# A change to a kernel

A Trainium2 kernel in Tile. Each change is traced through the code before it is run; then its result is given, and at the end why.

## The inputs

From the reference program:

~~~python
D_MODEL = 1024
BATCH = 1
SEQ = 1024
DEPTH = 1
ATTN_WIDTH = 512
N_HEADS = 8
HEAD_DIM = 64
N_KV_GROUPS = 2
HEADS_PER_GROUP = N_HEADS // N_KV_GROUPS
KV_WIDTH = N_KV_GROUPS * HEAD_DIM
CMP_LEN = 32
CMP_STRIDE = 16
CMP_HIDDEN = 256
SEL_BLOCK = 64
SEL_TOPN = 16
WINDOW = 512
Q_BLOCK = 64
N_BRANCH = 3
ROPE_THETA = 10000.0
SSM_WIDTH = D_MODEL - ATTN_WIDTH
SSM_GROUP = 16
SSM_GROUPS = SSM_WIDTH // SSM_GROUP
SSM_STATE = 64
SSM_CHUNK = 128
DT_MIN = 1e-3
DT_MAX = 1e-1
EPS = 1e-6
IN_WIDTH = ATTN_WIDTH + 6 * KV_WIDTH + ATTN_WIDTH + N_BRANCH * N_HEADS + 2 * SSM_WIDTH
kernel_name = "hymba_nsa_s5_hybrid"
~~~

## The kernel

This version passes the check below. Parts that the changes do not touch are left out, as marked.

~~~python
import math
from contextlib import ExitStack, contextmanager
import ml_dtypes
import numpy as np
import concourse.bass as bass
import concourse.tile as tile
from concourse import mybir
from concourse._compat import with_exitstack
F32 = mybir.dt.float32
F32R = mybir.dt.float32r
BF = mybir.dt.bfloat16
F16 = mybir.dt.float16
I32 = mybir.dt.int32
AF = mybir.ActivationFunctionType
OP = mybir.AluOpType
AX = mybir.AxisListType
T = 1024
D = 1024
NT = 8
EPS = 1e-6
NEG = -1.0e30
P15 = 32768.0
ORD = """
xb1 sc1 sc0 xl_0 sq3 sq0 sq1 sq2 xb2 rstd0 xrow ma0 xb0 ma5 mb0 xo0 mb1 xo2 xl_1 sq4 sq7 xo5 kvaw0 sq5 lb xo4 xo1 xo3
mg mc0 sq6 h00 rstd1 xsc xp0 mb6 mb3 ma1 xp3 mb2 kva0 mc1 xp6 xp7 xp1 ma2 ma3 mc2 kvaw1 xo6 xo7 eo xp4 mb5 kvaw4 kvaw5
mc3 h01 tb kvaw2 mc5 h10 kva1 h20 xp2 kva2 cU1 xp5 h30 mb4 cU0 ma7 h11 h21 kvaw3 kvaw6 ll h31 ma4 h50 mb7 mc7 pu mc4
h40 u0m u1m ma6 mc6 s5l u2m u3m h61 h70 h71 kva3 kva4 kva5 h60 kva6 kvaw7 kva7 h41 u4m h51 u5m s5p tabf kpa0 kpa1
kpan0 u6m u7m kvb0 kvb1 kpan1 cKC u0 sw prep0 kvb2 kvb3 xl0 kpat1 kvb4 kpat0 cu2 tab0 prep1 kvb5 mats0 scan0 kvb6 kvb7
mats1 kpb0 kpb1 kpbn0 u1 cu3 tab1 u2 kpbn1 xl1 mod0 qaw0 out0 u3 prep2 scan1 tab2 kpbt1 out1 cVC cmpk cmpv kpbt0 xl2
mod1 mod2 qaw1 qaw2 qaw3 mats2 qaw4 hidk qaw5 cok mod3 qa0 qa1 qa2 mod4 qaw6 qaw7 qa3 tab3 qa4 qa5 prep3 mod5 mod6 qa6
qa7 qp0 qp1 qpn0 qs0 qpn1 hidv tq xl3 qw0 scan2 qs1 gw mats3 cz0 qr0 qb0 qb1 cov scan3 scalev cmpK qb2 qb3 qb4 qb5
z0_0 cz2 z0_1 out2 mod7 gates g2 qt00 qb6 qb7 qpb0 cz1 qpb1 modf z0_2 qt01 z0_3 qpbn0 qpbn1 qsb1 z0_4 z0_5 z0_6 z0_7
out3 kt qsb0 ca0 ha00 z1_0 ha01 hs01 hb00 hc00 z1_1 z1_2 qw1 qr1 hb01 ct0 ha02 z1_3 hc01 z1_4 ha03 hs03 hb02 hb03 ha04
cz3 z1_5 hc02 ha05 hs05 hb04 hb05 z1_6 z1_7 yp00 z2_0 qt10 hc03 hc04 ha06 ha07 hc05 z2_1 z2_2 z2_3 z2_4 ub00 qt11 ub01
hs07 hb06 ha10 ca1 hb07 cz4 ha11 z2_5 hs11 hb10 z2_6 hc06 hc07 z2_7 hc10 ub02 ub03 qw2 yp01 z3_0 z3_1 hb11 qr2 ct1
ha12 ha13 hs13 hb12 hb13 hc11 hc12 ub04 ub05 z3_2 z3_3 ha14 ub06 ha15 cz5 hc13 hs15 hb14 z3_4 z3_5 ub07 z3_6 z3_7 qt20
z4_0 ha16 ha17 ub10 z4_1 hb15 hs17 yp02 hc14 z4_2 z4_3 hc15 hb16 ca2 ha20 hb17 ub11 ub12 hc16 qt21 cz6 z4_4 z4_5 z4_6
ha21 hs21 ha22 hb20 z4_7 yp03 z5_0 yp10 hc17 ub13 ub14 hb21 ub15 z5_1 qw3 hc20 qr3 z5_2 ha23 hs23 hb22 hc21 z5_3 ub16
cz7 z5_4 z5_5 ha24 hb23 ha25 hs25 hb24 ct2 hc22 z5_6 z5_7 hc23 hc24 yp11 z6_0 ub17 ha26 z6_1 qt30 z6_2 z6_3 hb25 z6_4
# ... lines 40 to 50 stand in the diff
ha46 ao51 ha47 hs47 hb46 ao50 ao00 hc44 hb47 hc45 hc46 ub40 ub41 ub42 ub43 ub44 ub45 ub46 hc47 ub47
""".split()
FLG = dict(
    cw1280="d", cw1408="d", cw1536="d", cw1664="d", cw1816="d", cw1944="d", cw2072="d", cw2200="d", cw2328="d",
    cw2456="d", cw512="d", cw640="d", h00="p", h01="d", h10="p", h11="d", h20="p", h21="p", h30="p", h31="d", h40="d",
    h41="d", h50="p", h51="d", h60="d", h61="p", h70="p", h71="d", kw0="p", kw1="p", kw2="d", kw3="d", kw4="d", kw5="d",
    kw6="p", kw7="d", prep0="d", prep1="p", prep2="p", prep3="d", pw0="d", pw1="d", pw2="d", pw3="d", qw0="d", qw1="d",
    qw2="d", qw3="d", qw4="d", qw5="d", qw6="d", qw7="d", sq0="d", sq1="a", sq2="a", sq3="d", sq4="d", sq5="d", sq6="a",
    sq7="a", tab0="d", tab1="d", tab2="d", tab3="p", tabf="d")
N4, N2, F2 = 16, 12, 6
SMB = 11
OA, OB = [0, 1, 2, 3], [7, 6, 5, 4]
O_Q, O_KC, O_VC, O_KV, O_ZA, O_G, O_U, O_ZS = 0, 512, 640, 768, 1280, 1792, 1816, 2328
def f32(ap):
    return ap.bitcast(F32)
@with_exitstack
def hymba(ctx: ExitStack, tc: tile.TileContext, t, out, dbg=None):
    nc = tc.nc
    pe, act, dve, pool, sp = nc.tensor, nc.scalar, nc.vector, nc.gpsimd, nc.sync
    dbg = dbg or {}
    DQ = {"y": {"p": pool, "s": sp, "a": act}[FLG.get("y", "p")]}
    const = ctx.enter_context(tc.tile_pool(name="const", bufs=1))
    dram = ctx.enter_context(tc.tile_pool(name="dram", bufs=1, space=bass.MemoryType.DRAM))
    pools = {}
    def open_pool(name, bufs, side):
        pools[name] = g = tc.tile_pool(name=name, bufs=bufs, side=side, reuse_waits="tile")
        return g.__enter__()
    def close_pool(name):
        pools.pop(name).__exit__(None, None, None)
    cur = {"w4": N4, "w2": N2}
    def w4(shape, dt, name):
        return cur["pool"].tile(shape, dt, name=name, tag="w4", bufs=cur["w4"])
    def w2(shape, dt, name):
        return cur["pool"].tile(shape, dt, name=name, tag="w2", bufs=cur["w2"])
    def f2(shape, dt, name):
        return (cur["f2"].tile(shape, dt, name=name, tag="f2", bufs=F2) if "f2" in cur else w2(shape, dt, name))
    def ws(shape, dt, name, bufs=2):
        return cur["pool"].tile(shape, dt, name=name, bufs=bufs)
    psum = {}
    def open_psum(name, S, mm, pv, qt):
        pools[name] = g = tc.tile_pool(name=name, space=bass.MemoryType.PSUM, reuse_waits="tile")
        psum["pool"], psum["S"], psum["mm"], psum["pv"], psum["qt"] = g.__enter__(), S, mm, pv, qt
    def pst(n, name, tag):
        return psum["pool"].tile([128, n], F32, name=name, tag=tag, bufs=psum[tag])
    def pss(name):
# ... lines 96 to 104 left out
    def dma(o, i, c="a"):
        QUEUE.get(c, sp).dma_start(o, i)
    def load(name, shape, src, dt=F32):
        x = const.tile(shape, dt, name=name)
        dma(x[:], src)
        return x
    def stt(o, a, s, b, o0, o1, **kw):
        dve.scalar_tensor_tensor(out=o, in0=a, scalar=s, in1=b, op0=o0, op1=o1, **kw)
    def tt(e, o, a, b, op):
        e.tensor_tensor(out=o, in0=a, in1=b, op=op)
# ... lines 115 to 119 left out
    def rsqrt(y, v, n):
        r = ws([128, 32], F32, "rsq", 1)[:, :n]
        ts(dve, y.bitcast(I32), v.bitcast(I32), -0.5, 1597463007.0, OP.mult, OP.add)
        for _ in range(3):
            stt(r, y, -0.5, y, OP.mult, OP.mult)
            tt(dve, r, r, v, OP.mult)
            stt(y, r, 1.5, y, OP.add, OP.mult)
    def halves(k):
        return slice(512 * k, 512 * k + 512)
# ... lines 129 to 142 left out
    xr = t["x"].rearrange("(a p) d -> p a d", p=128)
# ... lines 144 to 146 left out
    cr = w4([1, 1024], F32, "cr")
    dma(cr[:], t["c"].rearrange("(a d) -> a d", a=1))
    ident = load("ident", [128, 128], t["ident"])
    def x_load(hf):
        for i in range(4 * hf, 4 * hf + 4):
            dma(xt[hf][:, i % 4, :], xr[:, i, :])
# ... lines 153 to 156 left out
    def split_w(hi, lo, raw, low_on):
        act.copy(hi, raw)
        tt(low_on, lo, raw, f32(hi), OP.subtract)
    def fetch_w(hi, lo, src):
        pool.dma_start(hi, src)
        act.activation(lo, f32(hi), AF.Copy, scale=-1.0)
        pool.dma_start(lo, src, accum_op=OP.add)
    sc = w4([128, 1024], F32, "sc")
    ones = w2([1, 128], F32, "ones")
    dve.memset(ones[:], 1.0)
    def sc_half(n):
        pcb = ppv("pcb")
        pe.matmul(pcb[:], ones[:], cr[:, halves(n)], start=True, stop=True)
        act.activation(sc[:, halves(n)], pcb[:], AF.Tanh, scale=0.5)
        stt(sc[:, halves(n)], sc[:, halves(n)], 1.0, pcb[:], OP.add, OP.mult)
    macc = const.tile([128, 24], F32, name="macc")
    mod = const.tile([128, 24], F32, name="mod")
    def mod_chunk(j):
        w = w4([128, 1024], F32, "wada")
        dma(w[:], t["w_adaT"][j * 128:(j + 1) * 128, :], "m")
        stt(w[:], w[:], 1.0, sc[:], OP.mult, OP.mult, accum_out=macc[:, j:j + 1])
    ss = const.tile([128, NT], F32, name="ss")
    rstd = const.tile([128, NT], F32, name="rstd")
    def x_squares(i, on):
        sq = w4([128, 1024], F32, "sq")
        xi = xt[i // 4][:, i % 4, :]
        if on is act:
            act.activation(sq[:], xi, AF.Square, accum_out=ss[:, i:i + 1])
        else:
            stt(sq[:], xi, 1.0, xi, OP.mult, OP.mult, accum_out=ss[:, i:i + 1])
# ... lines 187 to 201 left out
    def x_row():
# ... lines 203 to 205 left out
        rb = w2([128, 512], F32, "rb")
        act.copy(rb[:], pr[:])
# ... lines 208 to 215 left out
    def x_out2(k):
        o, p = x_block(1, k, ppv("ptr")[:])
        act.copy(o, p)
    hhi = [hp.tile([128, 4, 1024], F32R, name=f"hhi{i}") for i in range(2)]
    hlo = [hp.tile([128, 4, 1024], F32R, name=f"hlo{i}") for i in range(2)]
    def H(k, lo=False):
        return (hlo if lo else hhi)[k // 4][:, k % 4, :]
# ... lines 223 to 225 left out
    def mod_gains():
        ts(dve, hng[:, 0], ng[:], 0.5, None, OP.mult)
        stt(hng[:, 1], bada[:, 8:16], 1.0, ng[:], OP.add, OP.mult)
# ... lines 229 to 231 left out
    def h_chunk(k, half, low_on):
        hf = w2([128, 512], F32, "hf")
        hi = H(k)[:, halves(half)]
        for o in (hi, hf[:]):
            act.activation(o.rearrange("p (i j) -> p i j", i=4), xt[half][:, :, k * 128:(k + 1) * 128], AF.Identity,
                           scale=gs[:, k:k + 1], bias=sh[:, k:k + 1])
        lo = H(k, True)[:, halves(half)]
        if low_on is None:
            act.activation(lo, f32(hi), AF.Copy, scale=-1.0)
            pool.dma_start(lo, hf[:], accum_op=OP.add)
        else:
            tt(low_on, lo, hf[:], f32(hi), OP.subtract)
    class TProj:
        def __init__(s, off, tiles, other=None, low_on=pool):
# ... lines 246 to 249 left out
        def weights(s, k):
            w = w4([128, 2, 512], F32R, "wsp")
            s.w[k] = w
            if s.low_on is None:
                fetch_w(w[:, 0, :], w[:, 1, :], winr[:, k, s.off:s.off + 512])
                return
            raw = w2([128, 512], F32, "wraw")
            dma(raw[:], winr[:, k, s.off:s.off + 512], "p")
            split_w(w[:, 0, :], w[:, 1, :], raw[:], s.low_on)
        def mms(s, k):
            if k == 0:
                s.p = [pss("ptp") for _ in range(2)]
            w = s.w.pop(k) if s.last else s.w[k]
            for n, i in enumerate(s.tiles):
                p = s.p[n // 2][:, halves(n % 2)]
# ... lines 265 to 269 left out
    def c_weights(off):
        hi = w4([128, 8, 128], F32R, "wh1")
        lo = w4([128, 8, 128], F32R, "wl1")
        cw[off] = hi, lo
        on = FLG.get('cw%d' % off, 'd')
        if on == 't':
            fetch_w(hi[:], lo[:], winr[:, :, off:off + 128])
            return
        raw = w4([128, 8, 128], F32, "wr1")
        dma(raw[:], winr[:, :, off:off + 128], "c")
        split_w(hi[:], lo[:], raw[:], {'p': pool, 'd': dve}[on])
    def c_mms(p, w, half, k):
        hi, lo = w
        for w, l in ((hi, False), (lo, False), (hi, True)):
            pe.matmul(p[:], w[:, k, :], H(k, l)[:, halves(half)], start=(k == 0 and w is hi and not l),
                      stop=(k == 7 and l))
    def c_proj(off, evac):
        w = cw.pop(off)
        for half in range(2):
            p = pmm("pcp")
            for k in range(8):
                c_mms(p, w, half, k)
            evac(p, half)
    def tables():
        cs = w2([128, 2, 8, 32], F32, "cs")
        for n, x in enumerate(("cos", "sin")):
            dma(cs[:, n], t[x])
        g = const.tile([128, 4, 64], F32, name="gains")
        dma(g[:].rearrange("p a d -> p (a d)"), t["gains"].partition_broadcast(128))
        for h in range(2):
            dma(gq8[64 * h:64 * h + 64, :], t["gains"][0:64].rearrange("(d a) -> d a", a=1))
# ... lines 301 to 309 left out
    def head_squares(s1, p, n):
        sqh = w4([128, 16, 64], F32, "sqh")
# ... lines 312 to 318 left out
    def rope(o, a, tab):
        cb_ = w4([128, 2, 512], F32, "ropeb")
# ... lines 321 to 328 left out
        for h, op in ((0, OP.subtract), (1, OP.add)):
# ... lines 330 to 334 left out
    def square_sum(o, x, shape):
        junk = w4(shape, F32, "junk")
        act.activation(junk[:], x, AF.Square, accum_out=o)
    def scale_values():
# ... lines 339 to 345 left out
        ts(dve, v[:, 1:2], v[:, 1:2], MAG, None, OP.subtract)
# ... lines 347 to 350 left out
        for n in range(3):
            if n < 2:
                vr = w4([128, 16, 64], F32, "VR")
# ... lines 354 to 357 left out
                stt(dst[:, :, 64:128], src, s_, dst[:, :, 0:64], OP.mult, OP.subtract)
                continue
            for g in range(2):
# ... lines 361 to 363 left out
                stt(dst[:, 64:128], src, v[gs_, 2:3], dst[:, 0:64], OP.mult, OP.subtract)
    def kv_post(p, i, s1, half):
        pr = p[:].rearrange("p (t b s g d) -> p (t b) s g d", t=2, b=2, s=2, g=2)
        kk = w2([128, 4, 2, 64], F32, "kk")
        act.copy(kk[:], pr[:, :, 0])
        act.copy(V32[:, i:i + 2].rearrange("p t (b g) d -> p (t b) (g d)", g=2),
# ... lines 370 to 372 left out
        head_squares(s1[:, 8 * half:8 * half + 8], kk[:].rearrange("p m g d -> p (m g) d"), 8)
        return lambda r1: kv_norm(kk, i, r1[:, 8 * half:8 * half + 8])
    def kv_norm(kk, i, r1):
        k8 = kk[:].rearrange("p m g d -> p (m g) d")
        tt(dve, k8, k8, r1[:, :, None].to_broadcast([128, 8, 64]), OP.mult)
        kr = w4([128, 8, 2, 64], F32, "kr")
        for j in range(2):
            kj = kk[:, 2 * j:2 * j + 2]
            tt(dve, kj, kj, gains[:, 1:3, None, :].to_broadcast([128, 2, 2, 64]), OP.mult)
        rope(kr, k8, lambda k: cs[:, k, i:i + 2, None, :])
        def part2():
            kh = w4([128, 4, 256], F32R, "kh")
            for j in range(2):
# ... lines 386 to 389 left out
                ks = kh[:, :, 128 * j:128 * j + 128]
                act.copy(ks, pt4)
                tt(dve, ks[64:128], pt4[64:128], f32(ks[64:128]), OP.subtract)
            dma(kTd[:, :, i * 128:i * 128 + 256], f32(kh[:]), "k")
        return part2
    qd = [dram.tile([128, 2, 512], F32, name=f"qd{i}") for i in range(4)]
    def q_post(p, i, s1, half):
        head_squares(s1[:, 16 * half:16 * half + 16], p[:].rearrange("p (h d) -> p h d", d=64), 16)
        return lambda r1: q_norm(p, i, r1[:, 16 * half:16 * half + 16])
    def q_norm(p, i, r1):
        qn = w4([128, 2, 4, 2, 64], F32, "qn")
# ... lines 401 to 404 left out
        return lambda: dma(qd[i // 2][:].rearrange("p a d -> p (a d)"), qn[:].rearrange("p t j g d -> p (t j g d)"), "q")
    def post(key, proj, n, i0, part, width):
        if n == 0:
            st[key] = [ws([128, 32], F32, "s1", 1), [], None]
        st[key][1].append(part(proj.p[n], i0 + 2 * n, st[key][0], n))
    def post2(key, n, width):
        s1, parts, r1 = st[key]
        if r1 is None:
            st[key][2] = r1 = head_rstd(s1[:, :2 * width], 2 * width)
        st[f"{key}{n}"] = parts[n](r1)
    gcol = const.tile([128, 8, 24], F32, name="gcol")
    def gate_weights():
        raw = w4([128, 8, 24], F32, "graw")
        w = w4([128, 8, 48], F32R, "gw")
        dma(raw[:], winr[:, :, O_G:O_G + 24], "w")
        split_w(w[:, :, 0:24], w[:, :, 24:48], raw[:], pool)
        return w
    def gates(w):
        gsb = w4([128, 1024], F32, "gsb")
        for half in range(2):
            p = pmm("pg")
            for k in range(8):
                for l in (False, True):
                    pe.matmul(p[:48, :], w[:, k, :], H(k, l)[:, halves(half)], start=(k == 0 and not l),
                              stop=(k == 7 and l))
            act.copy(gsb[:48, halves(half)], p[:48, :])
        def part2():
            pt = ppv("pgt")
            for i in range(NT):
                pe.transpose(pt[:, i * 48:(i + 1) * 48], gsb[:48, i * 128:(i + 1) * 128], ident[:48, :48])
            p3 = pt[:, :384].rearrange("p (a c) -> p a c", c=48)
            act.copy(gcol[:], p3[:, :, 0:24])
# ... lines 437 to 445 left out
    def exp_parts(x, w):
        xc, n, r, q, n1, n2 = (sm(w) for _ in range(6))
        ts(dve, xc, x, -160.0, 160.0, OP.max, OP.min)
        ts(dve, n, xc, 1.4426950408889634, MAG, OP.mult, OP.add)
        ts(dve, n, n, MAG, None, OP.subtract)
        stt(r, n, -0.693359375, xc, OP.mult, OP.add)
        stt(r, n, 2.12194440e-4, r, OP.mult, OP.add)
# ... lines 453 to 458 left out
        ts(dve, n1, n1, MAG, None, OP.subtract)
        tt(dve, n2, n, n1, OP.subtract)
# ... lines 461 to 464 left out
    def exp_full(o, x, w=16):
        n1, n2, q = exp_parts(x, w)
        stt(o, q, 1.0, n1, OP.add, OP.mult)
        tt(dve, o, o, n2, OP.mult)
        return n1, n2, q
    def reduce_2pi(o, x):
        k = sm()
        ts(dve, k, x, 0.15915494309189535, MAG, OP.mult, OP.add)
        ts(dve, k, k, MAG, None, OP.subtract)
        stt(o, k, -6.28125, x, OP.mult, OP.add)
        stt(o, k, -1.9350051879882812e-3, o, OP.mult, OP.add)
        stt(o, k, -3.0199159819567e-7, o, OP.mult, OP.add)
    def sincos(s, c, sh_, r, w):
# ... lines 478 to 485 left out
        stt(s, s, 1.0, y, OP.add, OP.mult)
# ... lines 487 to 497 left out
    def cmul(ore, oim, ar, ai, br, bi, t1, t2, e=dve):
        tt(e, t1, ar, br, OP.mult)
        tt(e, t2, ai, bi, OP.mult)
        tt(e, ore, t1, t2, OP.subtract)
# ... lines 502 to 506 left out
    def s5_loads():
        sp_ = const.tile([128, 3, 16], F32, name="s5p")
        raw = w2([128, 512], F32, "s5b")
        bc = w4([128, 1024], F32, "s5c")
        dma(sp_[:], t["s5_a"], "s")
        dma(raw[:], t["s5_bc"][:, 0:2, :].rearrange("p a n -> p (a n)"), "s")
        dma(bc[:, 0:512], t["s5_bc"][:, 2:4, :].rearrange("p a n -> p (a n)"), "s")
        par["in"] = sp_, raw, bc
    def s5_params():
        sp_, raw, bc = par.pop("in")
        ts(pool, bc[:, 256:512], bc[:, 256:512], -1.0, 0.0, OP.mult, OP.add)
        are, aim, ldt = sp_[:, 0, :], sp_[:, 1, :], sp_[:, 2, :]
# ... lines 519 to 525 left out
        (xre, x8), (thr, th8r), (rho1, r8), (sn, s8), (cs_, c8), (shf, _) = ((x_[:, k, :], x_[:, k + 1, :])
# ... lines 527 to 538 left out
        stt(emx, tn, -1.0, emx, OP.add, OP.add)
# ... lines 540 to 547 left out
        stt(w1, w1, -2.0, emx, OP.mult, OP.add)
# ... lines 549 to 551 left out
        d4, d5, d6, lre, lim, fre, fim = (sm() for _ in range(7))
        dve.reciprocal(d4, w2_)
        tt(dve, lre, are, d4, OP.mult)
        stt(lim, aim, -1.0, d4, OP.mult, OP.mult)
        cmul(fre, fim, w1, P[:, 1, :, 1], lre, lim, d5, d6)
        ta, tb = w2([128, 512], F32, "ta"), w2([128, 512], F32, "tb")
# ... lines 558 to 567 left out
    def u_job(s, ready=None):
        U = w4([128, 8, 128], F32, "U")
        def evac(p, half):
            act.copy(U[:, :, 64 * half:64 * half + 64].rearrange("p i j -> p j i"),
                     p[:].rearrange("p (j i) -> p j i", i=8))
        if ready:
            for half in range(2):
                evac(ready[half], half)
        else:
            c_proj(O_U + 128 * s, evac)
        dma(ud[s][:], U[:], "u")
    def s5_first(e):
        first = w4([128, 2, 16, 32], F32, "s5f")
        turn = par["x"][:, 0:6, :].rearrange("p (k m) r -> p k m r", k=2)
        par["tab"] = first, turn
        ta, tb = w2([128, 512], F32, "ta"), w2([128, 512], F32, "tb")
# ... lines 584 to 595 left out
    class S5:
        def __init__(o, s):
            o.s = s
        def prep(o):
            s, P = o.s, par["P"]
            o.BD = w2([128, 2, 4, 64], F32, "BD")
# ... lines 602 to 607 left out
            W = s4([128, 2, 512], F32, "s5W", 1)
            CA = s4([128, 2, 4, 8, 16], F32, "s5CA", 1 - s % 2)
# ... lines 610 to 612 left out
            ta, tb, tc_, td = (w2([128, 512], F32, n) for n in ("ta", "tb", "tc_", "td"))
# ... lines 614 to 616 left out
            pe_ = {'p': pool, 'd': dve}[FLG.get('prep%d' % s, 'p')]
# ... lines 618 to 622 left out
            tt(pe_, o.CA[1], a1, a2, OP.subtract)
            pw_ = {'p': pool, 'd': dve}[FLG.get('pw%d' % s, 'd')]
            cmul(W4[0], W4[1], pb(0, 0), pb(1, 0), xb("bbr"), xb("bbi"), v4_(tc_[:]), v4_(td[:]), pw_)
        def tables(o, e=pool):
            pr = slice(4 * o.s, 4 * o.s + 4)
            first, turn = par["tab"]
            tab = w4([128, 2, 4, 128], F32, "s5tab")
            o.tab = tab[:, 0], tab[:, 1]
            t5 = tab[:].rearrange("p k r (a b) -> p k r a b", a=4)
            act.copy(t5[:, :, :, 0, :], first[:, :, pr, :])
            bf = lambda k: first[:, k, pr, None, :].to_broadcast([128, 4, 3, 32])
            bt = lambda k: turn[:, k, :, pr].rearrange("p m r -> p r m")[:, :, :, None].to_broadcast([128, 4, 3, 32])
            ta, tb = (w2([128, 512], F32, n)[:, :384].rearrange("p (r a b) -> p r a b", r=4, a=3) for n in ("ta", "tb"))
            cmul(t5[:, 0, :, 1:4, :], t5[:, 1, :, 1:4, :], bf(0), bf(1), bt(0), bt(1), ta, tb, e)
        def mats(o):
            o.Tm = s4([128, 8, 128], F32, "s5T", 1 - o.s % 2)
            o.Bm = s4([128, 8, 128], F32, "s5B", 0)
            pool.memset(o.Tm[:], 0.0)
            Kt = w4([16, 8, 128], F32, "Kt")
# ... lines 642 to 650 left out
            for h in range(2):
                act.copy(Kt[:, h:8:2, :], pk[32 * h:32 * h + 16, :].rearrange("p (g m) -> p g m", g=4))
            for k in range(8):
                dma(o.Tm[16 * (7 - k):16 * (8 - k), :, 16 * k:128], Kt[:, :, 0:128 - 16 * k], "t")
            for k in range(2):
# ... lines 656 to 658 left out
                act.copy(o.Bm[:, :, 64 * k:64 * k + 64], pw[:].rearrange("p (g n) -> p g n", n=64))
            up, dn = slice(0, 64), slice(64, 128)
            hold = w2([128, 512], F32, "hold")
            fl = lambda x: x.rearrange("p r i c -> p (r i c)")
            act.copy(hold[dn], fl(o.CA[0])[dn])
            act.copy(fl(o.CA[0])[dn], fl(o.CA[1])[up])
            act.copy(fl(o.CA[1])[up], hold[dn])
        def xload(o):
            o.X = s4([128, 8, 128], F32, "s5X", 1 - o.s % 2)
            udr = ud[o.s][:].rearrange("(g c) i j -> c i g j", c=16)
            for k in range(8):
                dma(o.X[16 * (7 - k):16 * (8 - k)], udr[:, k], "x")
        def scan(o):
            vv = []
            rho = w2([128, 4, 128], F32, "rho")
            act.copy(rho[:], par["r8"][:, 4 * o.s:4 * o.s + 4, None].to_broadcast([128, 4, 128]))
            dve.memset(rho[:, :, 0:1], 0.0)
            rho = rho[:].rearrange("p r j -> p (r j)")
            zw = w4([128, 2, 512], F32, "zw")
            z = [zw[:, 0], zw[:, 1]] + [w2([128, 512], F32, "z")[:] for _ in range(3)]
            z3 = [x.rearrange("p (r j) -> p r j", r=4) for x in z]
            for g2 in range(2):
# ... lines 681 to 684 left out
                for k in range(2):
                    act.copy(z[k][64 * g2:64 * g2 + 64], pvv[64 * k:64 * k + 64, :])
# ... lines 687 to 692 left out
            tt(dve, z[3], z[3], z[0], OP.subtract)
# ... lines 694 to 700 left out
            tt(dve, z[2][up], z[2][up], z[3][up], OP.subtract)
            tt(dve, z[3][up], z[2][dn], z[3][dn], OP.subtract)
# ... lines 703 to 705 left out
        def out(o):
            for h in range(2):
# ... lines 708 to 712 left out
                Y = w2([128, 4, 128], F32, "Y")
                act.copy(Y[:], py[:].rearrange("p (g j) -> p g j", g=4))
                ydr = yd[o.s][:].rearrange("(r h c) i j -> h r i c j", c=16, h=2)[h]
                for r in range(4):
                    dma(ydr[r], Y[:, r], "y")
# ... lines 718 to 723 left out
    def cmp_job(off, nm):
        G = [w4([128, 8, 2, 64], F32, "G") for _ in range(2)]
        pos = ws([128, 16], F32, "pos")
        dma(pos[:], t["pos_" + nm], "w")
# ... lines 728 to 730 left out
        def evac(p, half):
            for g in range(2):
                for jj in range(2):
                    src = p[64 * g:64 * g + 64, :].rearrange("p (n i) -> p i n", i=16)[:, jj:16:2, :]
                    e = act.copy
                    gsl = slice(64 * jj, 64 * jj + 64)
                    n0 = 32 * half
# ... lines 738 to 743 left out
    def cmp_hidden(b, nm):
# ... lines 745 to 747 left out
        dma(w2s[:], t["w2_" + nm].rearrange("(k p) n -> p k n", p=128), "w")
        ph = ppv("ph")
        for k in range(16):
            if k % 2 == 0:
                w1 = w2([128, 2, 256], F32, "w1s")
                dma(w1[:], w1r[:, k:k + 2, :], "w")
# ... lines 754 to 760 left out
        hx = w2([128, 2, 128], F32, "hx")
        hy = w2([128, 2, 128], F32, "hy")
# ... lines 763 to 769 left out
        stt(f(hy), f(hy), 1.0, f(hx), OP.add, OP.mult)
        HID[nm] = hy, w2s
    def cmp_out(b, nm):
# ... lines 773 to 776 left out
        act.copy(kvc[:, b, :], pc[:, :64])
    def cmp_k():
        pool.memset(kcT[:], 0.0)
        kcn = w2([128, 2, 64], F32, "kcn")
# ... lines 781 to 783 left out
        for a in range(2):
            stt(kcn[:, a, :], kvc[:, 0, :], r1[:, 0:1], gains[:, 3, :], OP.mult, OP.mult)
        pt = ppv("pkct")
        pe.transpose(pt[:, :128], kcn[:].rearrange("p a d -> p (a d)"), ident[:])
        for g in range(2):
            sl = slice(64 * g, 64 * g + 64)
            act.copy(kcT[sl, sl], pt[sl, sl])
    zad = dram.tile([128, 4, 1024], F32, name="zad")
    zsd = [dram.tile([128, 8, 128], F32, name=f"zsd{s}") for s in range(4)]
    def z_pieces(s, ssm):
        off = (O_ZS if ssm else O_ZA) + 128 * s
        hold = {}
        def piece(n):
            half, q4 = n // 4, n % 4
            if n == 0:
                hold["w"] = cw.pop(off)
                hold["z"] = w4([128, 1024], F32, "zz")
# ... lines 801 to 803 left out
            for k in (2 * q4, 2 * q4 + 1):
                c_mms(p, hold["w"], half, k)
            if q4 < 3:
                return
            th_ = w2([128, 512], F32, "zth")
            act.activation(th_[:], p[:], AF.Tanh, scale=0.5)
            if ssm:
                o = z_[:].rearrange("p (i j) -> p j i", i=8)[:, 64 * half:64 * half + 64, :]
                f = lambda x: x.rearrange("p (j i) -> p j i", i=8)
                stt(o, f(th_[:]), 1.0, f(p[:]), OP.add, OP.mult)
            else:
                stt(z_[:, halves(half)], th_[:], 1.0, p[:], OP.add, OP.mult)
            if half:
                dma((zsd[s][:].rearrange("p i j -> p (i j)") if ssm else zad[:, s, :]), z_[:], "z")
# ... lines 818 to 826 left out
    M = {}
    def late_loads():
        for x, n in ((dsk, "ssm_d"), (glb, "glu_b"), (cmask, "cmask"), (dmask, "dmask")):
            dma(x[:], t[n])
        ts(dve, glb[:], glb[:], 0.5, None, OP.mult)
        dve.tensor_copy(identb[:], ident[:])
    def y_prep(hf, s):
        if (s, hf) == (0, 0):
            M["y"] = {}
        if hf == 0:
            M["y"][s] = s4([128, 2, 512], F32, "y", 0)
        u_ = f2([128, 512], F32, "pu_")
        y_ = f2([128, 512], F32, "py_")
        sel = lambda d: d[s][:, 4 * hf:4 * hf + 4, :].rearrange("p i j -> p (i j)")
        dma(u_[:], sel(ud), "e")
        dma(y_[:], sel(yd), "e")
        stt(y_[:], u_[:], dsk[:, s:s + 1], y_[:], OP.mult, OP.add)
        act.activation(u_[:], y_[:], AF.Square, scale=math.sqrt(0.044715))
        stt(u_[:], u_[:], 1.0, y_[:], OP.add, OP.mult)
        act.activation(u_[:], u_[:], AF.Tanh, scale=math.sqrt(2.0 / math.pi))
        stt(M["y"][s][:, hf], u_[:], 1.0, y_[:], OP.add, OP.mult)
    def glu_load():
        M["glw"] = []
        for k in range(4):
            w = w2([128, 512], F32, "glw")
            dma(w[:], t["glu_w"][128 * k:128 * k + 128, :], "g")
            M["glw"].append(w)
    def glu(hf, m):
        y, glw = M["y"], M["glw"]
        p = pmm("pglu")
        for k in range(4):
            pe.matmul(p[:], glw[k][:, 128 * m:128 * m + 128], y[k][:, hf], start=k == 0, stop=k == 3)
        tg = f2([128, 512], F32, "tg")
        act.activation(tg[:], p[:], AF.Tanh, scale=0.25, bias=glb[:, m:m + 1])
        zz = f2([128, 512], F32, "zz")
        dma(zz[:], zsd[m][:, 4 * hf:4 * hf + 4, :].rearrange("p i j -> p (i j)"), "G")
        stt(tg[:], tg[:], 1.0, y[m][:, hf], OP.add, OP.mult)
        v = lambda x: x[:].rearrange("p (i t j) -> p i t j", i=4, t=8)
        o = M["ps"][:, :, 128 * m:128 * m + 128].rearrange("p t (j i) -> p i t j", i=8)[:, 4 * hf:4 * hf + 4]
        tt(dve, o, v(tg), v(zz), OP.mult)
    def gate_row():
        M["gate"] = gate = cur["f2"].tile([128, 1024], F32, name="gate")
        for h in range(2):
            p = pmm("pgate")
            for n in range(4):
                j = 16 + 4 * h + n
# ... lines 873 to 898 stand in the diff
        dma(qw[:].rearrange("p h d -> p (h d)"), qd[i // 2][:, i % 2, :], "Q")
        Q[i] = {"w": qw}
    def q_rope(i):
        qr = w4([128, 8, 2, 64], F32, "qr")
        rope(qr, Q[i]["w"][:], lambda k: rq[:, k, i:i + 1, None, :])
        Q[i]["r"] = qr
    def q_trans(i, g):
        qr = Q[i]["r"]
        pt = pqt("pqr")
        for j in range(4):
            pe.transpose(pt[:, j * 128:(j + 1) * 128], qr[:, 2 * j + g].rearrange("p a d -> p (a d)"), ident[:])
        qh = w2([128, 4, 128], F32R, "qh")
        ql = w2([128, 4, 128], F32R, "ql")
        fl = lambda x: x[:].rearrange("p a b -> p (a b)")
        act.activation(fl(qh), pt[:], AF.Copy, scale=0.125)
        stt(fl(ql), pt[:], 0.125, f32(fl(qh)), OP.mult, OP.subtract)
        Q[i][g] = qh, ql
    def cmp_attn(i):
        qw = Q[i].pop("w")
        qc = w2([128, 4, 128], F32, "qc")
        pt = pqt("pqc")
        for j in range(4):
            pe.transpose(pt[:, j * 128:(j + 1) * 128], qw[:, 2 * j:2 * j + 2].rearrange("p g d -> p (g d)"), ident[:])
        act.activation(qc[:].rearrange("p a b -> p (a b)"), pt[:], AF.Copy, scale=gq8[:, 0:1])
        pS = pqt("pc4")
        for j in range(4):
            pe.matmul(pS[:, j * 128:(j + 1) * 128], qc[:, j, :], kcT[:], start=j == 0, stop=False, skip_group_check=True)
        pe.matmul(pS[:], identb[:], cmask[:, i, None, :].to_broadcast([128, 8, 64]), start=False, stop=True,
                  skip_group_check=True)
        p8 = pS[:].rearrange("p (a n) -> p a n", a=8)
        Sc = w2([128, 8, 64], F32, "Sc")
        mc = ws([128, 8], F32, "mc")
        dve.tensor_reduce(out=mc[:], in_=p8, axis=AX.X, op=OP.max)
        ts(dve, mc[:], mc[:], -1.0e29, None, OP.max)
        tt(dve, Sc[:], p8, mc[:, :, None].to_broadcast([128, 8, 64]), OP.subtract)
        act.activation(Sc[:], Sc[:], AF.Exp)
        lc = ws([128, 8], F32, "lc")
        dve.tensor_reduce(out=lc[:], in_=Sc[:], axis=AX.X, op=OP.add)
        ts(dve, lc[:], lc[:], 1e-30, None, OP.max)
        dve.reciprocal(lc[:], lc[:])
        gi = gcol[:, i, :].rearrange("p (g j b) -> p b j g", g=2, b=3)
        tt(dve, lc[:].rearrange("p (j g) -> p j g", g=2), lc[:].rearrange("p (j g) -> p j g", g=2), gi[:, 0], OP.mult)
        tt(pool, Sc[:], Sc[:], lc[:, :, None].to_broadcast([128, 8, 64]), OP.mult)
        hl = w2([128, 2, 512], F16, "hlc")
        Scf = Sc[:].rearrange("p a n -> p (a n)")
        act.copy(hl[:, 0], Scf)
        tt(pool, hl[:, 1], Scf, hl[:, 0], OP.subtract)
        Q[i]["hl"] = hl
    def cmp_trans(i):
        PTc = w2([128, 8, 128], F16, "PTc")
        sp.dma_start_transpose(PTc[:], Q[i].pop("hl")[:].rearrange("p a n -> p (a n)"))
        Q[i]["c"] = PTc
    PTS, UA = {}, {}
    ad = [dram.tile([128, 512], F32, name=f"ad{i}") for i in range(NT)]
    def wide(i, br, n, dt, name):
        if i < 4:
            if br == 0:
                M[name] = w4([128, n], dt, name)
            return M[name][:, br * n // 2:(br + 1) * n // 2]
        return w4([128, n], dt, name)[:]
    def head_a(i, h):
        g, j = h // 4, h % 4
        qh, ql = Q[i][g]
        if h % 2 == 0:
            M["st", i, h // 2] = ws([128, 3, 4], F32, "st", 4)
        st4 = M["st", i, h // 2]
# ... lines 965 to 973 left out
        def scores(br):
            _, nk, k0 = us[br]
# ... lines 976 to 992 left out
        for br in range(2):
            if i >= 4:
                us.append((pss("S"), i + 1 - br * k1, br * k1))
# ... lines 996 to 999 left out
        for br, (R, nk, k0) in enumerate(us):
# ... lines 1001 to 1005 left out
        UA[i, h] = [st4[:, 2, 2 * (h % 2) + br:2 * (h % 2) + br + 1] for br in range(2)], us, M.get("pp")
    def head_s(i, h):
        st = M.pop(("st", i, h // 2))
# ... lines 1009 to 1011 left out
    def head_b(i, h):
        st, us, _ = UA[i, h]
        hls = []
        for br, (pp, nk, k0) in enumerate(us):
# ... lines 1016 to 1018 left out
            hls.append(hl)
        UA[i, h] = st, us, hls, M.get("hl")
    def head_c(i, h):
        st, us, hls, hl2 = UA.pop((i, h))
        for br, (pp, nk, k0) in enumerate(us):
            W = nk * 128
            hl = hls[br]
            stt(hl[:, W:2 * W], pp[:, :W], st[br], hl[:, :W], OP.mult, OP.subtract)
# ... lines 1027 to 1031 left out
        if i < 4:
            PT = w4([128, 16, 128], F16, "PT")
# ... lines 1034 to 1042 left out
    def unit_b(i, h, br):
        g, j = h // 4, h % 4
        last = i == OB[-1]
        first = br == 0 and (j == 0 if last else h == 0)
        if first:
            PO[i] = ppv("po2")
        po = PO[i]
        o = po[:, h * 64:(h + 1) * 64]
        PT, nk, k0 = PTS.pop((i, h, br))
        def add(p, v, end=False):
            nonlocal first
            pe.matmul(o, p, v, start=first, stop=end, skip_group_check=True)
            first = False
        for kk in range(nk):
            v = V[:, k0 + kk, 2 * br + g]
            add(PT[:, kk, :], v[:, 0:64])
            add(PT[:, kk, :], v[:, 64:128])
            add(PT[:, nk + kk, :], v[:, 0:64])
        if br:
            PTc = Q[i]["c"]
            add(PTc[:, j, :], Vc[:, g, 0:64])
            add(PTc[:, j, :], Vc[:, g, 64:128])
            add(PTc[:, 4 + j, :], Vc[:, g, 0:64], j == 3)
        if br and j == 3 and (g or last):
            if i not in AO:
                AO[i] = w2([128, 8, 64], F32, "A")
            hs = slice(4 * g if last else 0, 4 * g + 4)
            act.activation(AO[i][:, hs, :], PO.pop(i)[:].rearrange("p (h d) -> p h d", d=64)[:, hs], AF.Copy)
            if g:
                Q.pop(i)
            if last:
                last_out(i, g)
            else:
                dma(ad[i][:], AO.pop(i)[:].rearrange("p h d -> p (h d)"), "A")
    AT = {}
    def attn_trans(i):
        A = w2([128, 8, 64], F32, "A")
        dma(A[:].rearrange("p h d -> p (h d)"), ad[i][:], "B")
        za = w2([128, 4, 128], F32, "za")
        dma(za[:], zad[:, :, i * 128:(i + 1) * 128], "C")
        pt = pmm("pat")
        for k in range(4):
# ... lines 1085 to 1104 stand in the diff
        kk = slice(2 * g, 2 * g + 2)
        pt = ppv("pat")
        for k in ks:
# ... lines 1108 to 1115 stand in the diff
    it = {}
    def I(name, *deps):
        def f(g):
            it[name] = g, deps
            return g
        return f
    fl = lambda n, d: FLG.get(n, d)
    eng = {"p": pool, "d": dve, "t": None}
    cs = gains = None
    kva = TProj(O_KV, (0, 1, 2, 3))
    first_ = ExitStack()
    first_.enter_context(in_order(dve, act))
    for n in range(2):
        I(f"sc{n}")(lambda n=n: sc_half(n))
        I(f"xl_{n}")(lambda n=n: x_load(n) if n else None)
        I(f"rstd{n}", *(f"sq{4 * n + i}" for i in range(4)))(lambda n=n: x_rstd(n))
        I(f"cU{n}")(lambda n=n: c_weights(O_U + 128 * n))
    for i in range(8):
        I(f"sq{i}", f"xl_{i // 4}")(lambda i=i: x_squares(i, {"a": act, "d": dve}[fl(f"sq{i}", "d" if i in (1, 3) else "a")]))
    for k in range(8):
        if k < 3:
            I(f"xb{k}")(lambda k=k: xb.update({k: x_block(0, k, (pmm, pmm, ppv)[k]("ptr")[:])}))
        I(f"xo{k}", "xrow", *([f"xb{k}"] if k < 3 else ["xb0", "xb1", "xb2"]))(lambda k=k: x_out(k))
        I(f"xp{k}", "xsc")(lambda k=k: x_out2(k))
        I(f"ma{k}", "sc0", "sc1")(lambda k=k: mod_chunk(8 + k))
        I(f"mb{k}", "sc0", "sc1")(lambda k=k: mod_chunk(k))
        I(f"mc{k}", "mg", f"ma{k}", f"mb{k}")(lambda k=k: mod_cols(k))
        for h in range(2):
            I(f"h{k}{h}", f"mc{k}", f"{'xp' if h else 'xo'}{k}")(
                lambda k=k, h=h: h_chunk(k, h, eng[fl(f"h{k}{h}", "d" if h and k % 2 == 0 and k else "p")]))
        def kw(k):
            kva.low_on = eng[fl(f"kw{k}", "p")]
            kva.weights(k)
        I(f"kvaw{k}")(lambda k=k: kw(k))
        I(f"kva{k}", f"kvaw{k}", f"h{k}0", *([f"kva{k - 1}"] if k else []))(lambda k=k: kva.mms(k))
        I(f"u{k}m", f"h{k}0", f"h{k}1", "pu", "cU0", "cU1", *([f"u{k - 1}m"] if k else []))(lambda k=k: u_mms(k))
    I("xrow", "rstd0")(x_row)
    def lb():
        dma(bada[:], t["b_ada"])
        dma(ng[:], t["norm_g"])
    I("lb")(lb)
# ... lines 1157 to 1161 left out
    I("pu", "xb0", "xb1", "xb2", *(f"xo{k}" for k in range(3)))(lambda: pu.extend([[ppv("pu0") for _ in range(2)], [pmm("pu1") for _ in range(2)]]))
    def u_mms(k):
        for s in range(2):
            for half in range(2):
                c_mms(pu[s][half], cw[O_U + 128 * s], half, k)
# ... lines 1167 to 1174 left out
    def s4(shape, dt, name, n):
        return s5p[n].tile(shape, dt, name=name, tag="s4")
    def p4(shape, dt, name):
        return pb.tile(shape, dt, name=name, tag="p4", bufs=4)
# ... lines 1179 to 1217 left out
    def modf():
        for n in range(8):
            stt(mod[:, 16 + n:17 + n], macc[:, 16 + n:17 + n], 0.5, bada[:, 16 + n:17 + n], OP.mult, OP.add)
# ... lines 1221 to 1244 left out
    I("scalev", "cov", "kpb1")(lambda: scale_values())
    I("gw")(lambda: st.update(gw=gate_weights()))
    I("gates", "gw", "u7m")(lambda: st.update(g2=gates(st["gw"])))
    I("g2", "gates")(lambda: st.pop("g2")())
    kT = pa = None
    def kt():
        nonlocal kT, pa
        close_pool("s5b")
        pa = open_pool("pa", 1, "right")
        kT = pa.tile([128, 4, 1024], F32R, name="kT")
        for n in range(2):
            for b in range(4):
                pool.dma_start(kT[:, b, halves(n)], kTd[:, b, halves(n)])
    I("kt", "kpbt0", "kpbt1", "kpat0", "kpat1", *(f"out{s}" for s in range(4)))(kt)
    jobs = [(0, True), (1, True), (2, True), (3, True), (0, False), (1, False), (2, False), (3, False)]
    off = lambda s, ssm: (O_ZS if ssm else O_ZA) + 128 * s
    zall = []
    for n, j in enumerate(jobs):
        I(f"cz{n}")(lambda j=j: c_weights(off(*j)))
        pieces = z_pieces(*j)
        for m in range(8):
            I(f"z{n}_{m}", *([f"z{n}_{m - 1}"] if m else [f"cz{n}", "u7m"]))(pieces[m])
        zall += [f"cz{n}", f"z{n}_7"]
    def second_pool():
        nonlocal pb
        close_pool("hp")
        pb = open_pool("pb", 1, "left")
        cur["f2"] = open_pool("pf", 1, "left")
        pc = open_pool("pc", 1, "left")
        M["ps"] = pc.tile([128, NT, 1024], F32, name="ps")
    pb = None
    order = OA + OB
    I("glul")(glu_load)
    for s in range(4):
        for h in range(2):
            I(f"yp{h}{s}", f"out{s}", "ll", *([f"yp{h}{s - 1}"] if s else ["yp03"] if h else []))(lambda s=s, h=h: y_prep(h, s))
    I("sp", "sw", "u7m", "gates", "qa7", "qb7", "kva7", "kvb7", "u2", "u3", "cmpk", "cmpv", *zall)(second_pool)
    I("grow", "sp", "modf")(gate_row)
    for h in range(2):
        for m in range(4):
            I(f"glu{h}{m}", "sp", "glul", f"yp{h}3")(lambda h=h, m=m: glu(h, m))
# ... lines 1286 to 1292 stand in the diff
            I(f"ao{i}{n}", f"at{i}", f"so{i}", "wo03")(lambda i=i, n=n: attn_out(i, n))
        I(f"at{i}", f"ub{i}7")(lambda i=i: attn_trans(i))
    it.pop(f"at{OB[-1]}")
    for n in range(2):
        it.pop(f"ao{OB[-1]}{n}")
    heads = [(i, h) for i in order for h in range(8)]
    for n, (i, h) in enumerate(heads):
        pi, ph = heads[n - 1]
        prev = lambda c: [f"{c}{pi}{ph}"] if n else []
        I(f"ha{i}{h}", "kt", "g2", f"qt{i}{h // 4}", *prev("ha"))(lambda i=i, h=h: head_a(i, h))
        if h % 2:
            I(f"hs{i}{h}", f"ha{i}{h}")(lambda i=i, h=h: head_s(i, h - 1))
        I(f"hb{i}{h}", f"hs{i}{h | 1}", *prev("hb"))(lambda i=i, h=h: head_b(i, h))
        I(f"hc{i}{h}", f"hb{i}{h}", *prev("hc"))(lambda i=i, h=h: head_c(i, h))
        I(f"ub{i}{h}", f"hc{i}{h}", f"ct{i}", "scalev", *prev("ub"), *([f"so{i}", "wo03"] if i == OB[-1] else []))(
            lambda i=i, h=h: (unit_b(i, h, 0), unit_b(i, h, 1)))
    for i in order:
        I(f"qw{i}", f"qs{i // 2}" if i < 4 else f"qsb{i // 2 - 2}")(lambda i=i: q_prep(i))
        I(f"qr{i}", f"qw{i}", "tq")(lambda i=i: q_rope(i))
        for g in range(2):
            I(f"qt{i}{g}", f"qr{i}")(lambda i=i, g=g: q_trans(i, g))
        I(f"ca{i}", f"qr{i}", "cmpK", "scalev", "g2")(lambda i=i: cmp_attn(i))
        I(f"ct{i}", f"ca{i}")(lambda i=i: cmp_trans(i))
    did = set()
    for n in ORD:
        g, deps = it[n]
        assert n not in did and did.issuperset(deps), ("order", n, [d for d in deps if d not in did])
        g()
        did.add(n)
    assert did == set(it), set(it) - did
    for p in ("ps1", "pc", "pf", "pb", "hp", "work", "pa", "s5a"):
        if p in pools:
            close_pool(p)
def arrange(inputs):
    g = lambda n: np.asarray(inputs[n])[0]
    a = {}
    a["x"] = g("x")
    a["c"] = g("c")
    a["w_adaT"] = g("w_ada").T
    a["b_ada"] = g("b_ada").reshape(24, 128).T
    a["norm_g"] = g("norm_g").reshape(8, 128).T
# ... lines 1334 to 1347 left out
    a["w_out"] = g("w_out")
# ... lines 1349 to 1351 left out
    tile_ = lambda v: np.ascontiguousarray(v.reshape(8, 128, -1).transpose(1, 0, 2))
    a["cos"] = tile_(cos)
    a["sin"] = tile_(sin)
    n = np.arange(64)
    ok = (n[None, :] * 16 + 31 <= np.arange(T)[:, None]) & (n[None, :] < 63)
    a["cmask"] = tile_(np.where(ok, 0.0, NEG)).astype(ml_dtypes.bfloat16)
# ... lines 1358 to 1375 left out
~~~

## The check

Each version is built for the chip and then run in the instruction-level simulator with its race detector on. The run must end, and the outputs must be finite and agree with the reference within bounds. A version can fail by a data race, a semaphore race, a deadlock, NaN or inf, wrong values, a read of memory that it has not written, or a refusal by the build. The simulator fills memory that was never written with NaN and refuses most reads of bytes that still belong to an earlier tile. Tile gives a tile its slot at its first write; tiles of one tag take their slots in the order in which the code first writes them, while other ready work may be reordered; a deadlock over slots is found when the kernel is built. The race detector takes semaphore waits and drains, with what follows from them, as order. Queue order serves between TensorE's matmuls and transposes, except in the row-tile case below; on another engine it does not order a compute instruction's write after an earlier compute instruction's read, whatever the distance. It also counts as data races, when nothing orders them, two engines on one PSUM bank and 32-partition quadrant, reads included; two matmuls from different row tiles of one tiling mode into one bank and quadrant; and two Pool instructions in which different Q7 cores both read or both write the same 16 partitions, the cores being counted from each operand's start partition. A wait on an engine's compute instruction covers its earlier compute instructions. Most reads of SBUF or PSUM bytes last written under another tensor's name are refused, padding included.

## Change 1, to the kernel above

~~~diff
--- before.py
+++ after.py
@@ -40,11 +40,11 @@
 z6_5 hc25 ha27 z6_6 z6_7 yp12 qt31 hs27 hb26 ca3 ha30 hb27 hc26 ha31 ub20 ub21 hs31 z7_0 z7_1 glul z7_2 z7_3 z7_4 hb30
 z7_5 hc27 hc30 z7_6 ha32 ha33 qw7 hb31 ub22 ub23 yp13 hs33 hb32 qr7 hc31 z7_7 sp hc32 glu00 grow ct3 ub24 ub25 ha34
 hb33 ub26 ub27 ha35 hs35 ha36 hb34 hb35 hc33 glu01 qt70 hc34 ub30 ub31 glu03 ha37 hs37 hb36 ha70 qt71 ca7 ct7 glu10
-hb37 hc35 ha71 hs71 hc36 glu02 hb70 glu11 qw6 qr6 ub32 ub33 hc37 ub34 hc70 glu12 ha72 hb71 wo10 ha73 wo11 hs73 hb72
-wo12 wo13 glu13 hc71 hc72 ha74 hb73 so0 ha75 hs75 hb74 hc73 ub35 ub36 ub37 ub70 ha76 qt60 so1 ha77 hb75 hs77 hc74 hc75
-ub71 ha60 qt61 hb76 hc76 hb77 hc77 ha61 hs61 hb60 ub72 so2 hb61 hc60 ub73 ca6 qw5 so3 wo00 qr5 ha62 ub74 so4 ub75 ha63
-hs63 hb62 hc61 so5 ha64 hb63 hc62 ub76 ha65 hs65 hb64 wo01 hb65 wo02 ct6 ha66 wo03 ub77 at7 ha67 hc63 hc64 qt50 hs67
-hb66 hc65 ca5 ha50 qw4 ub60 hb67 ub61 ub62 hc66 ha51 hs51 qt51 so7 hb50 qr4 ha52 hb51 hc67 ao70 ub63 so6 ub64 hc50
+hb37 hc35 ha71 hs71 hc36 glu02 hb70 glu11 qw6 qr6 ub32 ub33 hc37 ub34 hc70 glu12 ha72 hb71 ha73 hs73 hb72 glu13 wo10
+wo11 wo12 wo13 hc71 hc72 ha74 hb73 so0 ha75 hs75 hb74 hc73 ub35 ub36 ub37 ub70 ha76 qt60 so1 ha77 hb75 hs77 hc74 hc75
+ub71 ha60 qt61 hb76 hc76 hb77 hc77 ha61 hs61 hb60 ub72 so2 hb61 hc60 ub73 ca6 qw5 so3 qr5 ha62 ub74 so4 ub75 ha63 hs63
+hb62 hc61 so5 ha64 hb63 hc62 ub76 ha65 hs65 hb64 hb65 ct6 ha66 ub77 at7 ha67 hc63 hc64 qt50 hs67 hb66 hc65 ca5 ha50
+qw4 ub60 hb67 ub61 ub62 hc66 ha51 hs51 qt51 so7 hb50 qr4 ha52 hb51 hc67 ub63 so6 wo00 wo01 wo02 wo03 ao70 ub64 hc50
 ha53 hc51 hs53 hb52 hc52 ha54 hb53 ha55 hs55 hb54 hc53 ct5 at0 at1 ub65 ub66 ub67 ao10 ub50 ha56 ha57 ao11 at2 at6
 hb55 qt41 ca4 hs57 hc54 hb56 hc55 hb57 ao01 qt40 ha40 ha41 hs41 ao20 ub51 ub52 hb40 hc56 hc57 hc40 ha42 ha43 ub53 hs43
 ct4 hb41 hc41 hb42 hb43 at3 hc42 ao21 ao31 ao30 ub54 ub55 ao61 ao71 ha44 ao60 ha45 hs45 ub56 hb44 ub57 hc43 hb45 at5
@@ -873,26 +873,29 @@
                 pe.transpose(p[:, n * 128:(n + 1) * 128], mod[:, j:j + 1].to_broadcast([128, 128]), ident[:])
             act.copy(gate[:, halves(h)], p[:])
     def wout(half, k):
-        w = p4([128, 1024], F32, "wo") if half else s4([128, 1024], F32, "wo", 0)
+        w = p4([128, 1024], F32R, "wo"), s4([128, 1024], F32R, "wo", 0)
         r0 = 512 * half + 128 * k
-        dma(w[:], t["w_out"][r0:r0 + 128, :], "o")
-        for n in range(2):
-            stt(w[:, halves(n)], w[:, halves(n)], 0.125 if half else 1.0, M["gate"][:, halves(n)], OP.mult, OP.mult)
+        fetch_w(w[0][:], w[1][:], t["w_out"][r0:r0 + 128, :])
         M["wo", half, k] = w
     def outproj(p, a, half, n, ks=range(4)):
         for k in ks:
-            pe.matmul(p, a(k), M["wo", half, k][:, halves(n)], start=k == 0, stop=k == 3)
+            w = M["wo", half, k]
+            for m, (x, y) in enumerate(((0, 0), (0, 1), (1, 0))):
+                pe.matmul(p, a[x][:, k, :], w[y][:, halves(n)], start=k == 0 and m == 0, stop=k == 3 and m == 2)
+    def parts(a, tile_, on):
+        hi, lo = tile_([128, 4, 128], F32R, "oh"), tile_([128, 4, 128], F32R, "ol")
+        f = lambda x: x[:].rearrange("p a b -> p (a b)")
+        act.copy(f(hi), a)
+        tt(on, f(lo), a, f32(f(hi)), OP.subtract)
+        return hi, lo
     def ssm_out(i):
         ps = M["ps"]
-        sums = []
+        a = parts(ps[:, i, 0:512], f2, {"p": pool, "d": dve}[FLG.get(f"so{i}", "p")])
         for n in range(2):
-            xo = f2([128, 512], F32, "xo")
-            dma(xo[:], xr[:, i, halves(n)], "i")
             p = pmm("po")
-            outproj(p[:], lambda k: ps[:, i, 128 * k:128 * k + 128], 1, n)
-            sums.append((p, xo))
-        for n, (p, xo) in enumerate(sums):
-            tt(dve, ps[:, i, halves(n)], p[:], xo[:], OP.add)
+            outproj(p[:], a, 1, n)
+            stt(ps[:, i, halves(n)], p[:], 0.125, M["gate"][:, halves(n)], OP.mult, OP.mult)
+        pool.dma_start(ps[:, i, :], xr[:, i, :], accum_op=OP.add)
     Q = {}
     def q_prep(i):
         qw = w2([128, 8, 64], F32, "qnl")
@@ -1085,20 +1088,27 @@
             pe.transpose(pt[:, k * 128:(k + 1) * 128], A[:, 2 * k:2 * k + 2, :].rearrange("p a d -> p (a d)"), ident[:])
         zf = za[:].rearrange("p a b -> p (a b)")
         stt(zf, zf, vsc[:, 0:1], pt[:], OP.mult, OP.mult)
-        AT[i] = za
+        AT[i] = parts(zf, w2, {"p": pool, "d": dve}[FLG.get(f"at{i}", "p")])
     def attn_out(i, n):
         p = pmm("po")
-        outproj(p[:], lambda k: AT[i][:, k, :], 0, n)
+        outproj(p[:], AT[i], 0, n)
         out_half(i, n, p)
     def out_half(i, n, p):
-        o = M["ps"][:, i, halves(n)]
-        tt(dve, o, p[:], o, OP.add)
-        dma(out.rearrange("(a p) d -> p a d", p=128)[:, i, halves(n)], o, "O")
+        r = M["ps"][:, i, halves(n)]
+        o = f2([128, 512], F32, "o")
+        tt(dve, o[:], p[:], M["gate"][:, halves(n)], OP.mult)
+        on = FLG.get(f"ao{i}{n}", "d")
+        if on == "t":
+            pool.dma_start(o[:], r, accum_op=OP.add)
+        else:
+            tt({"p": pool, "d": dve}[on], o[:], o[:], r, OP.add)
+        dma(out.rearrange("(a p) d -> p a d", p=128)[:, i, halves(n)], o[:], "O")
     LO = {}
     def last_out(i, g):
         if g == 0:
             za = LO["za"] = f2([128, 4, 128], F32, "za")
             dma(za[:], zad[:, :, i * 128:(i + 1) * 128], "C")
+            LO["a"] = [f2([128, 4, 128], F32R, "oh") for _ in range(2)]
             LO["p"] = [pmm("po") for _ in range(2)]
         za = LO["za"]
         ks = (2 * g, 2 * g + 1)
@@ -1108,8 +1118,11 @@
             pe.transpose(pt[:, (k % 2) * 128:(k % 2 + 1) * 128], AO[i][:, 2 * k:2 * k + 2, :].rearrange("p a d -> p (a d)"),
                          ident[:])
         stt(za[:, kk], za[:, kk], vsc[:, 0:1], pt[:, :256].rearrange("p (a b) -> p a b", a=2), OP.mult, OP.mult)
+        hi, lo = LO["a"]
+        act.copy(hi[:, kk], za[:, kk])
+        tt(dve, lo[:, kk], za[:, kk], f32(hi[:, kk]), OP.subtract)
         for n in range(2):
-            outproj(LO["p"][n][:], lambda k: za[:, k, :], 0, n, ks)
+            outproj(LO["p"][n][:], LO["a"], 0, n, ks)
             if g:
                 out_half(i, n, LO["p"][n])
     st = {}
@@ -1286,7 +1299,7 @@
     glus = [f"glu{h}{m}" for h in range(2) for m in range(4)]
     for h in range(2):
         for k in range(4):
-            I(f"wo{h}{k}", "grow", *([f"wo{h}{k - 1}"] if k else []), *([] if h else glus))(lambda h=h, k=k: wout(h, k))
+            I(f"wo{h}{k}", "grow", *([f"wo{h}{k - 1}"] if k else []), *(glus if h else [f"so{i}" for i in range(NT)]))(lambda h=h, k=k: wout(h, k))
     for i in range(NT):
         I(f"so{i}", "wo13", *glus)(lambda i=i: ssm_out(i))
         for n in range(2):
~~~

### Trace

1. The hunks, in order.
- ORD: wo10..wo13 move behind glu13; wo00..wo03 move behind so6; ao70 follows wo03. The lines from `ha53 hc51` on are unchanged.
- `wout`: two F32R tiles per k, tag p4 (pb, 4 slots) and tag s4 (s5p[0]), filled by `fetch_w`; the gate multiply is gone.
- `outproj`: three matmuls per k, from hi and lo parts.
- `parts`: two new [128,4,128] F32R tiles, "oh" and "ol", tag f2 or w2.
- `ssm_out`: parts in f2, gate on evacuation, x added by an accumulating DMA into ps.
- `attn_trans`: `AT[i]` becomes two w2 tiles where it was the one tile za.
- `out_half`: a new f2 tile "o", gate multiply, add, store.
- `last_out`: two f2 tiles and a split per g.
- deps: wo0k wait for all so.

2. Does the assertion on ORD hold? wo10 needs grow and the glus; glu13 stands just before it. so0 follows wo13. The so order is 0,1,2,3,4,5,7,6, then wo00, whose deps are all eight so. ao70 needs at7, so7 and wo03, all earlier. ub40 needs so4 and wo03, both earlier. It holds.

3. Do p4 and s4 have room? wo1k takes four p4 and four s4 tiles; y in s5p[0] had four live together, since `glu` reads `y[k]` for k 0..3, so four slots exist, and the glus come first. wo00 takes the same slots after so6, the last reader of wo1k. Closed.

4. Are the new operands legal? `pool.dma_start(hi, src)` goes F32 to F32R, a cast; the Trainium skill's DMA page ties cast and accumulate to GpSimd issue, which is where they are. `act.activation(lo, f32(hi), AF.Copy, scale=-1.0)` then `accum_op=OP.add` gives src - hi, and Tile orders the accumulate after the write. `tt(dve, o[:], p[:], gate)` has one PSUM input. The `parts` subtraction on Pool reads SBUF only, since `zf` and `ps` are SBUF. Closed.

5. Are the values right? Old half 1: w * 0.125 * gate; new: `stt(ps, p, 0.125, gate)`, then x added. Old half 0: w * gate; new: p * gate + ps. In `ssm_out` the split reads ps[:, i, 0:512] before the stt writes it; both accesses are tracked on one tile, so this is a WAR that Tile orders. The start flag is on k == 0 and m == 0, the stop on k == 3 and m == 2. In `last_out`, ks = 0,1 then 2,3 keep one group open as before. Values agree.

6. f2 has 6 slots. `ssm_out` holds oh, ol; `last_out` holds za and two parts, with o tiles passing through. At most 3 are held for long. Closed.

7. w2 has `N2` = 12 slots (`N4, N2, F2 = 16, 12, 6`; `cur = {"w4": N4, "w2": N2}`). Each held `AT[i]` now costs 2. Does the unchanged tail of ORD fit? The counting first needs a test on the unchanged code near ca7: glw 4 (until glu13), PTc3, qh/ql of 70 and 71 (4), Sc, hl: 11. This fits 12, so the method agrees with the constant.

8. From at7. Live before it: qh61, ql61 (until ha67), PTc6 (until ub67), qw5 (until ca5): 4. at7 adds A, za, oh, ol: 8, leaving 6. ha67 frees two: 4. qt50: 6. ca5 leaves hl5 for qw5: 6. qw4: 7. qt51: 9. ao70 frees nothing, because ao71 also reads AT7. ha53 frees qh50 and ql50: 7. ct5 swaps hl5 for PTc5: 7.
 Live then: AT7 (2), PTc6, PTc5, qw4, qh51, ql51.

9. at0: peak 11, after it 9. at1: A and za make 11, oh 12; ol takes A's slot, since A's transposes precede the stt. After it 11. ub67 takes A for i = 6: 12, then frees PTc6 and A: 10. ha57 frees qh51 and ql51: 8. ao10 and ao11 are both done: AT1 is freed, 6. These pass.

10. at2: after it 8. at6: peak 12, after it 10: AT0, AT7, AT2, AT6 (8), PTc5, qw4. Next in ORD: `hb55 qt41 ca4`. qt41 takes qh41 and ql41: 12.
 ca4: qc can take qw4's slot, since the pqc transposes are qw4's last reads and precede qc's write. Sc can take qc's, since the pS matmuls read qc before Sc is written. Then `hl = w2([128, 2, 512], F16, "hlc")` is first written by `act.copy(hl[:, 0], Scf)`, which reads Sc. Live: AT 8, PTc5, qh41, ql41, Sc = 12. hl is a thirteenth.
 With the old single za per AT the same point was 4 + 1 + 2 + Sc + hl = 9.

11. Can later work free a slot while hl waits? Tiles of one tag are first written in code order, so every later w2 tile waits behind hl.
- Sc: `tt(pool, hl[:, 1], Scf, hl[:, 0], ...)` reads it and needs hl.
- AT0: ao01 may run ahead, but ao00 stands near the end. Its pmm tile comes after at3's `pt = pmm("pat")`, whose first write reads at3's A, a w2 tile behind hl. Blocked.
- AT2: ao20 may run, but ao21 comes after at3, blocked by the same pmm order. AT6 (ao61, ao60) and AT7 (ao71) likewise come after at3.
- qh41 and ql41: last read in ha47, which stands behind ha40 in code order and so, by tag order, in its `S` tiles, and ha40 needs qt40, whose qh is a w2 tile behind hl. Blocked.

12. PTc5 is the remaining candidate: its last read is in ub57, which needs hc56 and hc57. In ORD, qt40, ha40 and ha41 stand before hc56 and hc57. For i >= 4, `wide` gives each head branch its own w4 tile, and ha40's scores need qh40, which is blocked. A w4 tile first written in hc56 would be held behind ha40's by tag order. The lines that make these tiles in `head_a` and the PT for i >= 4 are left out, so this link is likely rather than shown. ub54..ub57 also come after at3, though they use pv and not mm.

13. If PTc5 did free, hl would get its slot, but ct4 and qt40 follow. qt40 then needs two slots with AT 8, qh41, ql41 and hl4 live (11): one free, qh40 fits, ql40 does not. hl4 frees only after ct4's PTc4 is written, and that tile follows ql40 in code order. The AT tiles stay blocked behind at3 and qh41 behind ha40, which needs ql40. So the cycle closes even then.

14. Step 12's gap therefore does not matter. What remains open is whether a left-out line raises `cur["w2"]`; the printed lines set it to N2 only.

15. Weighing: order, values, operand rules and the p4, s4 and f2 slots close. The w2 tag does not: doubling AT's held tiles while the tail of ORD stays as tuned asks for 13 slots of 12 at ca4, with every release behind the blocked tile. The build's slot search would be expected to find this before any run. Forecast: deadlock over slots.

Verdict before the run: it deadlocks (chance of passing: 10 in 100).

### Result

The version deadlocked.

~~~text
DeadlockException: Deadlock detected!
Tile hlc_6872 (needed by I-6873, InstTensorCopy from kernel.py::947) is waiting for a slot of tag 'w2' of pool 'work' (bufs=12); all of that tag's slots are held by PTc_6546, Sc_6860, oh_5963, oh_6558, oh_6816, oh_6830, ol_5964, ol_6559, ol_6817, ol_6831, qh_6843, ql_6844.
If the tiles on a line above must be live at the same time, raise bufs= for their tag or give some of them another tag.
  line 1385, in kernel: with tile.TileContext(nc) as tc:
~~~

## Trying a fix

Step 10 found this fault. `hlc_6872` is its thirteenth tile. The message's four `oh` and four `ol` are AT7, AT0, AT2 and AT6, beside PTc5, Sc, qh41 and ql41. A repair must finish both output halves of these blocks before `ca4`; slot count and splitting can stay.

~~~diff
--- before.py
+++ after.py
@@ -45,9 +45,10 @@
 ub71 ha60 qt61 hb76 hc76 hb77 hc77 ha61 hs61 hb60 ub72 so2 hb61 hc60 ub73 ca6 qw5 so3 qr5 ha62 ub74 so4 ub75 ha63 hs63
 hb62 hc61 so5 ha64 hb63 hc62 ub76 ha65 hs65 hb64 hb65 ct6 ha66 ub77 at7 ha67 hc63 hc64 qt50 hs67 hb66 hc65 ca5 ha50
-qw4 ub60 hb67 ub61 ub62 hc66 ha51 hs51 qt51 so7 hb50 qr4 ha52 hb51 hc67 ub63 so6 wo00 wo01 wo02 wo03 ao70 ub64 hc50
-ha53 hc51 hs53 hb52 hc52 ha54 hb53 ha55 hs55 hb54 hc53 ct5 at0 at1 ub65 ub66 ub67 ao10 ub50 ha56 ha57 ao11 at2 at6
-hb55 qt41 ca4 hs57 hc54 hb56 hc55 hb57 ao01 qt40 ha40 ha41 hs41 ao20 ub51 ub52 hb40 hc56 hc57 hc40 ha42 ha43 ub53 hs43
-ct4 hb41 hc41 hb42 hb43 at3 hc42 ao21 ao31 ao30 ub54 ub55 ao61 ao71 ha44 ao60 ha45 hs45 ub56 hb44 ub57 hc43 hb45 at5
-ha46 ao51 ha47 hs47 hb46 ao50 ao00 hc44 hb47 hc45 hc46 ub40 ub41 ub42 ub43 ub44 ub45 ub46 hc47 ub47
+qw4 ub60 hb67 ub61 ub62 hc66 ha51 hs51 qt51 so7 hb50 qr4 ha52 hb51 hc67 ub63 so6 wo00 wo01 wo02 wo03 ao70 ao71 ub64 hc50
+ha53 hc51 hs53 hb52 hc52 ha54 hb53 ha55 hs55 hb54 hc53 ct5 at0 ao00 ao01 at1 ub65 ub66 ub67 ao10 ub50 ha56 ha57 ao11 at2
+ao20 ao21 at6 ao61 ao60
+hb55 qt41 ca4 hs57 hc54 hb56 hc55 hb57 qt40 ha40 ha41 hs41 ub51 ub52 hb40 hc56 hc57 hc40 ha42 ha43 ub53 hs43
+ct4 hb41 hc41 hb42 hb43 at3 hc42 ao31 ao30 ub54 ub55 ha44 ha45 hs45 ub56 hb44 ub57 hc43 hb45 at5
+ha46 ao51 ha47 hs47 hb46 ao50 hc44 hb47 hc45 hc46 ub40 ub41 ub42 ub43 ub44 ub45 ub46 hc47 ub47
 """.split()
 FLG = dict(
~~~

Each moved `ao` follows its `at`, its `so` and `wo03`, so the assertion holds. No AT pair is then live at `ca4`, and the w2 count from `wo03` on peaks at 9 of 12. The matmuls move earlier in the mm tag, whose tiles are evacuated at once, and f2 gets one passing `o` per half. No pool grows. The risk left is a fault that the build had not reached, in the cast and accumulating DMAs of `fetch_w` or in numerics. Chance of passing: 77 in 100.

The patched version passed the check.

The run confirms that the moved `ao` entries let the build order every w2 tile; the patched version was not run on a chip. It cures the fault and keeps the split, giving up only the tuned delay of these output halves, first ones such as `ao20` and `ao60` included. "must finish both output halves of these blocks before `ca4`" is too strong: closing one pair there frees two slots, of which `hlc` needs one, though later tiles need slots as well. How few moves suffice was not tested.

## Why change 1 failed

Slots of one tag go out in the order in which the code first writes its tiles, so a holder whose last use needs a later tile of that tag cannot release its slot to an earlier one. The rule comes from the description of Tile under "The check". Before the change `AT[i]` held only za, so the same late `ao` entries left three w2 slots spare at `ca4`.

On a chip. The build stops while the instructions are being ordered, so no program exists and nothing reaches a chip.

The trace in hindsight. The forecast of the trace was right. Steps 7 to 10 decided it, and their recount matches the message.

Step 10's sum of 9 for the old single tiles stands, since the kernel before the change has the same four ATs open at ca4.

Step 12 leaned on left-out lines of `head_a`; the message, listing PTc as a holder, settles that it did not free in time. The message's `bufs=12` bears out step 14's reading of `cur["w2"]`, and the pass of the patched version bears out step 15's closing of order, values, operand rules and the other tags.

To carry over. When a change makes a held result take more tiles of a shared tag, recount that tag's live tiles along the issue order at each later first write, and where all slots are held, check that some holder's last use does not itself lie behind that write.
